# Transformer trunk: gated mixer, two feed-forward layers, windowed attention

A Trainium2 kernel in Tile, and a series of changes to it. Each change is traced through the code, then its result is given.

The kernel runs a gated mixer, a feed-forward layer, banded attention over eight head pairs and a second feed-forward layer on 1024 tokens of width 1024. Each operand of the main matrix products is split into a high and a residual F32R part, and TensorE sums products of those parts in PSUM. Sync-queue DMAs stream weights through the `w` pool, while ScalarE, VectorE and GpSimd scale, activate, normalise and split; `v` and the attention output pass through DRAM tiles. In attention, `att_steps` interleaves `scores`, `transposes` two items later and `values`, and the next pair's projections fill in between them. Dependencies between tile accesses and the slots of each tag order everything, and pools of a finished phase give their SBUF to the next one.

## The inputs

The reference program's inputs, by name, type and shape:

~~~text
x: float32 [1, 1024, 1024]
a_norm: float32 [1, 1024]
a_w_in: float32 [1, 1024, 4096]
a_sgu_norm: float32 [1, 2048]
a_w_spatial: float32 [1, 8, 128, 128]
a_b_spatial: float32 [1, 8, 128]
a_w_out: float32 [1, 2048, 1024]
kv_norm: float32 [1024]
w_kv: float32 [1024, 2048]
b_norm: float32 [1, 1024]
b_w_q: float32 [1, 1024, 1024]
b_rel_bias: float32 [1, 16, 513]
b_w_o: float32 [1, 1024, 1024]
ffn_norm: float32 [2, 1024]
ffn_w_gate_up: float32 [2, 1024, 5632]
ffn_w_down: float32 [2, 2816, 1024]
final_norm: float32 [1024]
~~~

## The kernel

This version passes the check below.

~~~python
from contextlib import ExitStack
import numpy as np
import concourse.bass as bass
import concourse.tile as tile
from concourse import mybir
from concourse.masks import make_identity
F32 = mybir.dt.float32
F32R = mybir.dt.float32r
I32 = mybir.dt.int32
AF = mybir.ActivationFunctionType
ALU = mybir.AluOpType
P = 128
D = 1024
S = 1024
KT = D // P
NTB = S // P
DFF_A = 2048
GA = 8
FF = 2816
FT = FF // P
NH = 16
HD = 64
NPAIR = NH // 2
WIN = 640
EPS = 1e-6
BIG = 3.0e38
MASK = 1.0e30
PBUFS = 5
FILL = 0.95
LAG = 2
HALF = (slice(0, 512), slice(512, 1024))
G_A, G_F0, G_F1, G_KV, G_B, G_FIN, G_SGU = 0, 8, 16, 24, 32, 40, 48
def _bc_mid(ap, n):
    return ap.rearrange("p (o c) -> p o c", o=1).broadcast_to([ap.shape[0], n, ap.shape[1]])
def _bc_last(ap, n):
    return ap.rearrange("p (c o) -> p c o", o=1).broadcast_to([ap.shape[0], ap.shape[1], n])
class Trunk:
    def __init__(self, tc, a, ctx):
        self.tc, self.nc, self.a, self.ctx = tc, tc.nc, a, ctx
        nc = self.nc
        cp = self.const = ctx.enter_context(tc.tile_pool(name="const", bufs=1))
        self.gv = cp.tile([P, 64], F32, name="gv")
        nc.sync.dma_start(self.gv, a["gv"])
        self.ident = cp.tile([P, P], F32, name="ident")
        make_identity(nc, self.ident)
        self.ones = cp.tile([P, P], F32, name="ones")
        nc.vector.memset(self.ones, 1.0)
        warm = cp.tile([P, 1], F32, name="warm")
        nc.scalar.activation(warm, self.ones[:, 0:1], AF.Gelu)
        self.hp = ctx.enter_context(tc.tile_pool(name="h", bufs=1))
        self.wp = ctx.enter_context(tc.tile_pool(name="w", bufs=1))
        self.wlist = []
        self.wnext = 0
        self.wq = []
        self.NW = 4
    def pool(self, stack, name, bufs, psum=False, dram=False):
        kw = {}
        if psum:
            kw["space"] = bass.MemoryType.PSUM
        if dram:
            kw["space"] = bass.MemoryType.DRAM
        else:
            kw["reuse_waits"] = "tile"
        return stack.enter_context(self.tc.tile_pool(name=name, bufs=bufs, **kw))
    def prep_w(self, parts=1):
        nc = self.nc
        if self.wnext >= len(self.wlist):
            return
        src, gain = self.wlist[self.wnext]
        self.wnext += 1
        raw = self.wp.tile([P, 1024], F32, name="wraw", bufs=2)
        w = 1024 // parts
        for i in range(parts):
            nc.sync.dma_start(raw[:, i * w:(i + 1) * w], src[:, i * w:(i + 1) * w])
        if gain is not None:
            r3 = raw.rearrange("p (k c) -> p k c", k=KT)
            nc.gpsimd.tensor_tensor(r3, r3, _bc_last(self.gv[:, gain:gain + KT], P), ALU.mult)
        hi = self.wp.tile([P, 1024], F32R, name="whi", bufs=self.NW)
        lo = self.wp.tile([P, 1024], F32R, name="wlo", bufs=self.NW)
        for i in range(parts):
            c = slice(i * w, (i + 1) * w)
            self.split(hi[:, c], lo[:, c], raw[:, c])
        self.wq.append((hi, lo))
    def take_w(self):
        return self.wq.pop(0)
    def split(self, hi, lo, src):
        self.nc.scalar.copy(hi, src)
        self.nc.vector.tensor_tensor(lo, src, hi.bitcast(F32), ALU.subtract)
    def h_tiles(self, k):
        hi = self.hp.tile([P, S], F32R, name=f"hhi{k}")
        lo = self.hp.tile([P, S], F32R, name=f"hlo{k}")
        return hi, lo
    def scaled_split(self, x_t, k, gain):
        nc = self.nc
        hi, lo = self.h_tiles(k)
        if gain is None:
            self.split(hi, lo, x_t)
        else:
            g = self.gv[:, gain + k:gain + k + 1]
            nc.scalar.activation(hi, x_t, AF.Copy, scale=g)
            nc.vector.scalar_tensor_tensor(lo, x_t, g, hi.bitcast(F32), ALU.mult, ALU.subtract)
        return hi, lo
    def square_add(self, pool, acc, src, first, eng=None):
        nc = self.nc
        eng = eng or nc.gpsimd
        for o in range(0, src.shape[1], 512):
            w = min(512, src.shape[1] - o)
            c = slice(o, o + w)
            if first:
                nc.scalar.activation(acc[:, c], src[:, c], AF.Square)
            else:
                sq = pool.tile([P, w], F32, name="sq", bufs=2)
                nc.scalar.activation(sq, src[:, c], AF.Square)
                eng.tensor_tensor(acc[:, c], acc[:, c], sq, ALU.add)
    def rsqrt(self, pool, out, total, n):
        nc = self.nc
        w = out.shape[1]
        ms = pool.tile([P, w], F32, name="ms", bufs=2)
        nc.vector.tensor_scalar(ms, total, 1.0 / n, EPS, ALU.mult, ALU.add)
        nc.vector.tensor_scalar(out.bitcast(I32), ms.bitcast(I32), -0.5, float(0x5F3759DF), ALU.mult, ALU.add)
        t = pool.tile([P, w], F32, name="nt", bufs=2)
        for _ in range(3):
            nc.vector.tensor_tensor(t, ms, out, ALU.mult)
            nc.vector.scalar_tensor_tensor(t, t, -0.5, out, ALU.mult, ALU.mult)
            nc.vector.scalar_tensor_tensor(out, t, 1.5, out, ALU.add, ALU.mult)
    def stats(self, pool, st, acc, rstd):
        nc = self.nc
        w = acc.shape[1] // P
        for n in range(w):
            nc.tensor.matmul(st[:, n:n + 1], acc[:, n * P:(n + 1) * P], self.ones[:, 0:1], start=True, stop=True)
        self.rsqrt(pool, rstd, st[:, 0:w], D)
    def broadcast(self, pool, bc, rstd, out):
        nc = self.nc
        w = rstd.shape[1]
        dg = pool.tile([P, w * P], F32, name="dg", bufs=1)
        nc.vector.tensor_tensor(
            dg.rearrange("p (n t) -> p n t", n=w), _bc_mid(self.ident, w), _bc_last(rstd, P), ALU.mult
        )
        nc.tensor.matmul(bc[:, 0:w * P], self.ones, dg, start=True, stop=True)
        if out is not None:
            nc.scalar.copy(out, bc[:, 0:w * P])
    def norm_input(self, pool, acc, x, gain):
        h = []
        for d in range(KT):
            h.append(self.scaled_split(x[d], d, gain))
            self.square_add(pool, acc, x[d], d == 0, self.nc.gpsimd if d < 6 else self.nc.vector)
        return h
    def mm_cols(self, ps, w, h, kts=None):
        nc = self.nc
        whi, wlo = w
        for kt in range(KT) if kts is None else kts:
            c = slice(kt * P, (kt + 1) * P)
            hhi, hlo = h[kt]
            for s in range(2):
                t = slice(s * 512, (s + 1) * 512)
                for i, (wt, ht) in enumerate(((whi, hhi), (whi, hlo), (wlo, hhi))):
                    nc.tensor.matmul(
                        ps[s], wt[:, c], ht[:, t],
                        start=(kt == 0 and i == 0), stop=(kt == KT - 1 and i == 2),
                    )
    def mm_rows(self, psum, name, ws, ys, x, d, t):
        nc = self.nc
        last = len(ws) - 1
        ps = psum.tile([P, 512], F32, name=name)
        o = ps[:, 0:t.stop - t.start]
        c = slice(d * P, (d + 1) * P)
        for j, ((whi, wlo), (yhi, ylo)) in enumerate(zip(ws, ys)):
            for i, (wt, yt) in enumerate(((whi, yhi), (whi, ylo), (wlo, yhi))):
                nc.tensor.matmul(o, wt[:, c], yt[:, t], start=(j == 0 and i == 0), stop=(j == last and i == 2))
        nc.vector.tensor_tensor(x[d][:, t], x[d][:, t], o, ALU.add)
    def rows_all(self, psum, name, ws, ys, x):
        for d in range(KT):
            for s in range(2):
                self.mm_rows(psum, name, ws, ys, x, d, HALF[s])
    def run(self, stop=None):
        a, nc = self.a, self.nc
        wl = self.wlist
        for t in range(16):
            wl.append((a["wv"][t], None))
        seq = []
        for c in range(16):
            seq.append(("wu", c))
            if c % 2 and c > 1:
                seq += [("wout", c - 3), ("wout", c - 2)]
        seq += [("wout", 14), ("wout", 15)]
        seq += self.ffn_order(0)
        for p in range(NPAIR):
            seq += [("wv_att", p), ("wk", p), ("wq", p)]
        seq += [("wo", t) for t in range(8)]
        seq += self.ffn_order(1)
        assert len(seq) == 32 + 2 * 3 * FT + 3 * NPAIR + 8
        gain = {"wk": G_KV, "wv_att": G_KV, "wq": G_B}
        for name, t in seq:
            wl.append((a[name][t], gain.get(name)))
        with ExitStack() as xs:
            self.ps8 = self.pool(xs, "ps8", 8, psum=True)
            xp = self.pool(xs, "x", 1)
            x = [xp.tile([P, S], F32, name=f"x{d}") for d in range(KT)]
            h = self.mixer_a(x, xp)
            if stop == "mixer":
                return self.dump(x)
            self.ffn(x, 0, xp)
            if stop == "ffn0":
                return self.dump(x)
            acc = self.const.tile([P, S], F32, name="rbc")
            h = self.norm_input(xp, acc, x, None)
        x = self.attention(h, acc)
        if stop == "att":
            return self.dump(x)
        self.ffn(x, 1, None)
        if stop == "ffn1":
            return self.dump(x)
    def dump(self, x):
        for d in range(KT):
            self.nc.sync.dma_start(self.a["out"][d], x[d])
    def ffn_order(self, layer):
        seq = []
        for f in range(0, FT, 2):
            seq += [(f"wg{layer}", f), (f"wup{layer}", f)]
            if f and not (layer == 1 and f == FT - 2):
                seq += [(f"wd{layer}", f - 2), (f"wd{layer}", f - 1)]
            seq += [(f"wg{layer}", f + 1), (f"wup{layer}", f + 1)]
        if layer == 1:
            seq += [(f"wd{layer}", FT - 4), (f"wd{layer}", FT - 3)]
        return seq + [(f"wd{layer}", FT - 2), (f"wd{layer}", FT - 1)]
    def mixer_a(self, x, xp):
        nc, a = self.nc, self.a
        with ExitStack() as st:
            dp = self.pool(st, "vdram", 1, dram=True)
            vd = dp.tile([GA, P, NTB, 256], F32, name="vd")
            cp = self.pool(st, "acst", 1)
            bbc = cp.tile([P, GA * P], F32, name="bbc")
            rstd = self.const.tile([P, NTB], F32, name="rstd")
            rstdv = cp.tile([P, NTB], F32, name="rstdv")
            ss = cp.tile([P, NTB, 4], F32, name="ss")
            psum = self.ps8
            wsr = cp.tile([P, GA, 2, P], F32R, name="wsr")
            acc = self.const.tile([P, S], F32, name="rbc")
            def bank():
                return psum.tile([P, 512], F32, name="ps")
            with ExitStack() as sv:
                tp = self.pool(sv, "avt", 1)
                ws = tp.tile([P, GA * P], F32, name="ws")
                h = [self.h_tiles(k) for k in range(KT)]
                def load_x(d, s):
                    t = HALF[s]
                    xt = x[d][:, t]
                    nc.scalar.dma_start(xt, a["xT"][d][:, t])
                    g = self.gv[:, G_A + d:G_A + d + 1]
                    hi, lo = h[d][0][:, t], h[d][1][:, t]
                    nc.scalar.activation(hi, xt, AF.Copy, scale=g)
                    nc.vector.scalar_tensor_tensor(lo, xt, g, hi.bitcast(F32), ALU.mult, ALU.subtract)
                    self.square_add(xp, acc[:, t], xt, d == 0)
                self.prep_w(2)
                for s in range(2):
                    for d in range(KT):
                        load_x(d, s)
                        if s == 0 and d in (0, 2, 4):
                            self.prep_w()
                nc.sync.dma_start(bbc, a["bsp"].partition_broadcast(P))
                wt = [self.take_w() for _ in range(4)]
                for fb in range(4):
                    for half in range(2):
                        ps = [bank() for _ in range(4)]
                        for kt in range(KT):
                            whi, wlo = wt[kt // 2]
                            c = slice((kt % 2) * 512, (kt % 2 + 1) * 512)
                            hhi, hlo = h[kt]
                            for tt in range(4):
                                n = half * 4 + tt
                                t = slice(n * P, (n + 1) * P)
                                nc.tensor.matmul(ps[tt], hhi[:, t], whi[:, c], start=(kt == 0), stop=False)
                                nc.tensor.matmul(ps[tt], hhi[:, t], wlo[:, c], start=False, stop=False)
                                nc.tensor.matmul(ps[tt], hlo[:, t], whi[:, c], start=False, stop=(kt == KT - 1))
                            if half == 1 and kt % 2:
                                self.prep_w()
                            if fb == 0 and kt == 5:
                                self.stats(tp, bank(), acc[:, HALF[half]], rstd[:, 4 * half:4 * half + 4])
                        if half == 1 and fb < 3:
                            wt = [self.take_w() for _ in range(4)]
                        for tt in range(4):
                            n = half * 4 + tt
                            vt = tp.tile([P, 512], F32, name="vt", bufs=4)
                            nc.scalar.activation(vt, ps[tt], AF.Gelu, scale=rstd[:, n:n + 1])
                            vsq = tp.tile([P, 512], F32, name="vsq", bufs=2)
                            nc.vector.tensor_tensor_reduce(
                                vsq, vt, vt, 1.0, 0.0, ALU.mult, ALU.add, ss[:, n, fb:fb + 1])
                            nc.sync.dma_start(vd[2 * fb:2 * fb + 2, :, n, :].rearrange("q p c -> p q c"),
                                              vt.rearrange("p (q c) -> p q c", q=2))
                        if fb == 0 and half == 1:
                            rbc = self.const.tile([P, S], F32, name="rbc")
                            for s in range(2):
                                self.broadcast(tp, bank(), rstd[:, 4 * s:4 * s + 4], rbc[:, HALF[s]])
                        if fb == 1 and half == 0:
                            nc.sync.dma_start(ws, a["wsT"])
                            for g in range(GA):
                                nc.vector.memset(ws[64:128, g * P:g * P + 64], 0.0)
                            self.split(wsr[:, :, 0, :], wsr[:, :, 1, :], ws.rearrange("p (g i) -> p g i", g=GA))
                sst = tp.tile([P, NTB], F32, name="sst")
                nc.vector.tensor_reduce(sst, ss, mybir.AxisListType.X, ALU.add)
                self.rsqrt(tp, rstdv, sst, DFF_A)
            with ExitStack() as su:
                up = self.pool(su, "upool", 1)
                yp = self.pool(su, "ypool", 1)
                ut, yt, vt, pm = {}, {}, {}, {}
                def prep_v(c, hf):
                    g, co = c // 2, (c % 2) * P
                    vr = up.tile([P, 4, P], F32, name="vr", bufs=2)
                    nc.sync.dma_start(vr, vd[g, :, hf * 4:hf * 4 + 4, co:co + P])
                    nc.vector.tensor_tensor(vr, vr, _bc_last(rstdv[:, hf * 4:hf * 4 + 4], P), ALU.mult)
                    vhi = up.tile([P, 4, P], F32R, name="vhi", bufs=2)
                    vlo = up.tile([P, 4, P], F32R, name="vlo", bufs=2)
                    self.split(vhi, vlo, vr)
                    vt[c, hf] = (vhi, vlo)
                def mix(c, n):
                    g, hf, m = c // 2, n // 4, n % 4
                    if n % 4 == 0:
                        pm["t"] = up.tile([P, 512], F32, name="mt", tag="t2", bufs=3)
                    if n % 2 == 0:
                        pm["ps"] = bank().rearrange("p (n e i) -> p n e i", n=2, e=2)
                    vhi, vlo = vt[c, hf]
                    ps, t = pm["ps"], pm["t"]
                    o = ps[:, n % 2]
                    nc.tensor.matmul(o, vhi[:, m, :], wsr[:, g], start=True, stop=False)
                    nc.tensor.matmul(o[:, 0, :], vlo[:, m, :], wsr[:, g, 0, :], start=False, stop=True)
                    if n % 2:
                        t2 = t[:, (m - 1) * P:(m + 1) * P].rearrange("p (n i) -> p n i", n=2)
                        gs = self.gv[:, G_SGU + c:G_SGU + c + 1]
                        nc.scalar.activation(t2, ps[:, :, 1, :], AF.Copy, scale=gs)
                        nc.gpsimd.tensor_tensor(t2, t2, _bc_mid(bbc[:, g * P:(g + 1) * P], 2), ALU.add)
                        nc.vector.scalar_tensor_tensor(t2, ps[:, :, 0, :], gs, t2, ALU.mult, ALU.add)
                    if n % 4 < 3:
                        return
                    if c + 1 < 16:
                        prep_v(c + 1, hf)
                    if hf == 0:
                        yt[c] = (yp.tile([P, S], F32R, name="yhi", bufs=3), yp.tile([P, S], F32R, name="ylo", bufs=3))
                    yhi, ylo = yt[c]
                    s = HALF[hf]
                    nc.vector.tensor_tensor(t, t, ut[c][:, s], ALU.mult)
                    self.split(yhi[:, s], ylo[:, s], t)
                def do_u(c):
                    ps = [bank(), bank()]
                    w = self.take_w()
                    for kt in range(KT):
                        self.mm_cols(ps, w, h, [kt])
                        if c:
                            mix(c - 1, kt)
                    self.prep_w()
                    u = up.tile([P, S], F32, name="u", bufs=2)
                    for s in range(2):
                        t = up.tile([P, 512], F32, name="ua", tag="t2", bufs=3)
                        nc.vector.tensor_tensor(t, ps[s], rbc[:, HALF[s]], ALU.mult)
                        nc.scalar.activation(u[:, HALF[s]], t, AF.Gelu)
                    ut[c] = u
                for hf in range(2):
                    prep_v(0, hf)
                for c in range(16):
                    do_u(c)
                    if c % 2 and c > 1:
                        ws2 = [self.take_w(), self.take_w()]
                        ys = [yt.pop(c - 3), yt.pop(c - 2)]
                        for d in range(KT):
                            if c == 15:
                                mix(15, d)
                            for s in range(2):
                                self.mm_rows(psum, "ps", ws2, ys, x, d, HALF[s])
                        self.prep_w()
                        self.prep_w()
                ws2 = [self.take_w(), self.take_w()]
                self.rows_late(psum, ws2, [yt.pop(14), yt.pop(15)], x)
                self.prep_w()
                self.prep_w()
        return h
    def rows_late(self, psum, ws, ys, x, tok=HALF, done=None):
        nc = self.nc
        units = [(d, t) for t in tok for d in range(KT)] if done else [(d, t) for d in range(KT) for t in tok]
        for b in range(0, len(units), 8):
            us = units[b:b + 8]
            ps = [psum.tile([P, 512], F32, name="ps") for _ in us]
            for j, ((whi, wlo), (yhi, ylo)) in enumerate(zip(ws, ys)):
                for (d, t), o in zip(us, ps):
                    c = slice(d * P, (d + 1) * P)
                    o = o[:, 0:t.stop - t.start]
                    for i, (wt, yt) in enumerate(((whi, yhi), (whi, ylo), (wlo, yhi))):
                        nc.tensor.matmul(o, wt[:, c], yt[:, t], start=(j == 0 and i == 0),
                                         stop=(j == len(ws) - 1 and i == 2))
                    if j == len(ws) - 1:
                        nc.vector.tensor_tensor(x[d][:, t], x[d][:, t], o, ALU.add)
                        if done:
                            done(d, t)
    def ffn(self, x, layer, sqp):
        nc, a = self.nc, self.a
        with ExitStack() as st:
            psum = self.ps8 if layer == 0 else self.pool(st, "psF", 8, psum=True)
            tp = self.pool(st, f"ft{layer}", 1)
            acc = self.const.tile([P, S], F32, name="rbc")
            rstd = self.const.tile([P, NTB], F32, name="rstd")
            if layer == 0:
                h = self.norm_input(sqp, acc, x, G_F0)
            else:
                h2 = self.pool(st, "h2", 1)
                old, self.hp = self.hp, h2
                h = self.norm_input(tp, acc, x, G_F1)
                self.hp = old
            yt = {}
            pend = {}
            def bank():
                return psum.tile([P, 512], F32, name="ps")
            def ytiles(f):
                if layer == 0:
                    return tp.tile([P, S], F32R, name="yhi", bufs=3), tp.tile([P, S], F32R, name="ylo", bufs=3)
                i = 2 * (f % 4)
                return (self.hp.tile([P, S], F32R, name=f"y{f}h", tag=f"hlo{i}"),
                        self.hp.tile([P, S], F32R, name=f"y{f}l", tag=f"hlo{i + 1}"))
            def proj(f, kind, mid=()):
                ps = [bank(), bank()]
                w = self.take_w()
                for kt in range(KT):
                    self.mm_cols(ps, w, h, [kt])
                    if kt in mid:
                        mid[kt]()
                self.prep_w()
                pend[kind, f] = ps
            def post(f, rbc):
                g, u = pend.pop(("g", f)), pend.pop(("u", f))
                yhi, ylo = ytiles(f)
                gs, us = [], []
                for s in range(2):
                    c = HALF[s]
                    t = tp.tile([P, 512], F32, name="ga", bufs=2)
                    nc.vector.tensor_tensor(t, g[s], rbc[:, c], ALU.mult)
                    gs.append(t)
                    b = tp.tile([P, 512], F32, name="ub", bufs=2)
                    nc.vector.tensor_tensor(b, u[s], rbc[:, c], ALU.mult)
                    us.append(b)
                for s in range(2):
                    c = HALF[s]
                    nc.scalar.activation(gs[s], gs[s], AF.Silu)
                    nc.vector.tensor_tensor(us[s], us[s], gs[s], ALU.mult)
                    self.split(yhi[:, c], ylo[:, c], us[s])
                yt[f] = (yhi, ylo)
            rbc = None
            for f in range(0, FT, 2):
                proj(f, "g")
                if f == 0:
                    rbc = self.const.tile([P, S], F32, name="rbc")
                    def spread():
                        for s in range(2):
                            self.broadcast(tp, bank(), rstd[:, 4 * s:4 * s + 4], rbc[:, HALF[s]])
                    proj(f, "u", {1: lambda: self.stats(tp, bank(), acc, rstd), 6: spread})
                else:
                    proj(f, "u")
                post(f, rbc)
                if f and not (layer == 1 and f == FT - 2):
                    ws2 = [self.take_w(), self.take_w()]
                    self.rows_all(psum, "ps", ws2, [yt.pop(f - 2), yt.pop(f - 1)], x)
                    self.prep_w()
                    self.prep_w()
                proj(f + 1, "g")
                proj(f + 1, "u")
                post(f + 1, rbc)
            if layer == 0:
                ws2 = [self.take_w(), self.take_w()]
                self.rows_late(psum, ws2, [yt.pop(FT - 2), yt.pop(FT - 1)], x)
                self.prep_w()
                self.prep_w()
                return
            ws4 = [self.take_w() for _ in range(4)]
            ys = [yt.pop(FT - 4 + i) for i in range(4)]
            parts = [slice(0, 512), slice(512, 768), slice(768, 1024)]
            accs, xgs = {}, {}
            def done(d, t):
                w = t.stop - t.start
                k = (t.start, d % 2)
                eng = nc.vector if d % 2 else nc.gpsimd
                if d < 2:
                    accs[k] = h2.tile([P, w], F32, name=f"facc{len(accs)}", tag=f"hlo{len(accs)}")
                self.square_add(tp, accs[k], x[d][:, t], d < 2, eng)
                for c in range(t.start, t.stop, 256):
                    k = (c, d // 4)
                    if d % 4 == 0:
                        xgs[k] = h2.tile([P, 4, 256], F32, name=f"xg{len(xgs)}", tag=f"hhi{len(xgs)}")
                    nc.scalar.activation(xgs[k][:, d % 4, :], x[d][:, c:c + 256], AF.Copy,
                                         scale=self.gv[:, G_FIN + d:G_FIN + d + 1])
            def finish(t):
                w = t.stop - t.start
                nb = w // P
                fr = tp.tile([P, nb], F32, name="fr", bufs=2)
                st = bank()
                for n in range(nb):
                    for e in range(2):
                        nc.tensor.matmul(st[:, n:n + 1], accs[t.start, e][:, n * P:(n + 1) * P], self.ones[:, 0:1],
                                         start=(e == 0), stop=(e == 1))
                self.rsqrt(tp, fr, st[:, 0:nb], D)
                yield
                bc = bank()
                self.broadcast(tp, bc, fr, None)
                for c in range(0, w, 256):
                    tok = slice(t.start + c, t.start + c + 256)
                    for q in range(2):
                        o = xgs[t.start + c, q]
                        nc.vector.tensor_tensor(o, o, _bc_mid(bc[:, c:c + 256], 4), ALU.mult)
                        nc.sync.dma_start(a["out"][4 * q:4 * q + 4, :, tok].rearrange("k p t -> p k t"), o)
                yield
            self.rows_late(psum, ws4, ys, x, (parts[0],), done)
            running = [finish(parts[0])]
            for t in parts[1:]:
                for d in range(KT):
                    self.mm_rows(psum, "ps", ws4, ys, x, d, t)
                    done(d, t)
                    if d in (2, 6):
                        next(running[-1])
                running.append(finish(t))
            for _ in running[-1]:
                pass
    def attention(self, h, acc):
        nc, a = self.nc, self.a
        with ExitStack() as st:
            dp = self.pool(st, "odram", 1, dram=True)
            od = dp.tile([NPAIR, P, S], F32, name="od")
            kq = self.pool(st, "kq", 1)
            pp = self.pool(st, "pp", 1)
            ps_s = self.pool(st, "pss", 1, psum=True)
            ps_t = self.pool(st, "pst", 1, psum=True)
            ps_pj = self.pool(st, "pspj", 3, psum=True)
            ps_o = self.pool(st, "pso", 1, psum=True)
            rstd = self.const.tile([P, NTB], F32, name="rstd")
            state = {}
            def norm():
                t = ps_t.tile([P, 1024], F32, name="pt")
                self.stats(pp, t, acc, rstd)
                t = ps_t.tile([P, 1024], F32, name="pt")
                state["rbc"] = self.const.tile([P, S], F32, name="rbc")
                for s in range(2):
                    self.broadcast(pp, t[:, HALF[s]], rstd[:, 4 * s:4 * s + 4], state["rbc"][:, HALF[s]])
            def proj_steps(p):
                cur = {}
                for kind in "vkq":
                    for kt in range(KT):
                        def step(kind=kind, kt=kt):
                            if kt == 0:
                                if p == 0 and kind == "k":
                                    t = ps_s.tile([P, 2, 512], F32, name="s")
                                    cur["ps"] = [t[:, 0, :], t[:, 1, :]]
                                else:
                                    cur["ps"] = [ps_pj.tile([P, 512], F32, name="pj") for _ in range(2)]
                                cur["w"] = self.take_w()
                            self.mm_cols(cur["ps"], cur["w"], h, [kt])
                            if p == 0 and kind == "v" and kt == 6:
                                norm()
                            if kt == KT - 1:
                                self.prep_w()
                                finish(p, kind, cur["ps"])
                        yield step
            def finish(p, kind, ps):
                f = kq.tile([P, S], F32, name="pf", bufs=1)
                rbc = state["rbc"]
                for s in range(2):
                    t = HALF[s]
                    if kind == "q":
                        nc.vector.scalar_tensor_tensor(f[:, t], ps[s], -(HD ** -0.5), rbc[:, t], ALU.mult, ALU.mult)
                    else:
                        nc.vector.tensor_tensor(f[:, t], ps[s], rbc[:, t], ALU.mult)
                if kind == "q":
                    qlo = kq.tile([P, S], F32R, name="qlo", bufs=2)
                    for j in range(2):
                        r, o = slice(64 * j, 64 * j + 64), slice(64 - 64 * j, 128 - 64 * j)
                        q = kq.tile([P, S], F32R, name="qd", bufs=3)
                        nc.scalar.copy(q[r], f[r])
                        nc.sync.dma_start(q[o].bitcast(F32), q[r].bitcast(F32))
                        nc.vector.tensor_tensor(qlo[r], f[r], q[r].bitcast(F32), ALU.subtract)
                        state[p, "q", j] = q
                    state[p, "qlo"] = qlo
                elif kind == "k":
                    for j in range(2):
                        r, o = slice(64 * j, 64 * j + 64), slice(64 - 64 * j, 128 - 64 * j)
                        k = kq.tile([P, S], F32R, name="kd", bufs=3)
                        nc.scalar.copy(k[r], f[r])
                        nc.vector.tensor_tensor(k[o], f[r], k[r].bitcast(F32), ALU.subtract)
                        state[p, "k", j] = k
                else:
                    vt = kq.tile([P, NTB, 2, P], F32R, name="vt", bufs=2)
                    tp = ps_t.tile([P, 1024], F32, name="pt")
                    for n in range(NTB):
                        nc.tensor.transpose(tp[:, n * P:(n + 1) * P], f[:, n * P:(n + 1) * P], self.ident)
                    t4 = tp.rearrange("p (n j d) -> p n j d", n=NTB, j=2)
                    for j in range(2):
                        nc.scalar.copy(vt[:, :, j, 0:64], t4[:, :, j, :])
                        nc.vector.tensor_tensor(vt[:, :, j, 64:128], t4[:, :, j, :], vt[:, :, j, 0:64].bitcast(F32),
                                                ALU.subtract)
                    state[p, "v"] = vt
            def load_bias(hd):
                nb = pp.tile([P, WIN], F32, name="nb", bufs=2)
                nc.sync.dma_start(nb, a["bias"][hd])
                nc.scalar.mul(nb, nb, -1.0)
                state["b", hd] = nb
            def scores(p, j, b):
                nk = min(b + 1, 5)
                nc_ = nk * P
                k0 = (b + 1 - nk) * P
                q, k, qlo = state[p, "q", j], state[p, "k", j], state[p, "qlo"]
                r = slice(64 * j, 64 * j + 64)
                qs = slice(b * P, (b + 1) * P)
                ps = ps_s.tile([P, 2, 512], F32, name="s")
                parts = 2 if nk == 5 else 1
                w = nc_ // parts
                for i in range(parts):
                    ks = slice(k0 + i * w, k0 + (i + 1) * w)
                    nc.tensor.matmul(ps[:, i, 0:w], q[:, qs], k[:, ks], start=True, stop=False)
                for i in range(parts):
                    ks = slice(k0 + i * w, k0 + (i + 1) * w)
                    nc.tensor.matmul(ps[:, i, 0:w], qlo[r, qs], k[r, ks], start=False, stop=True)
                pt = pp.tile([P, WIN], F32, name="p", bufs=PBUFS)
                mn = pp.tile([P, 1], F32, name="mn", bufs=4)
                nb = state["b", 2 * p + j]
                nc.vector.tensor_tensor_reduce(
                    pt[:, 0:nc_].rearrange("p (a b) -> p a b", a=parts), ps[:, 0:parts, 0:w],
                    nb[:, WIN - nc_:WIN].rearrange("p (a b) -> p a b", a=parts),
                    1.0, BIG, ALU.add, ALU.min, mn)
                sm = pp.tile([P, 1], F32, name="sm", bufs=4)
                nc.scalar.activation(pt[:, 0:nc_], pt[:, 0:nc_], AF.Exp, bias=mn, scale=-1.0, accum_out=sm)
                rc = pp.tile([P, 1], F32, name="rc", bufs=4)
                nc.vector.reciprocal(rc, sm)
                nc.vector.tensor_scalar(pt[:, 0:nc_], pt[:, 0:nc_], rc, None, ALU.mult)
                state["p", p, j, b] = pt
            def transposes(p, j, b):
                nk = min(b + 1, 5)
                pt = state.pop(("p", p, j, b))
                tp = ps_t.tile([P, 1024], F32, name="pt")
                for i in range(nk):
                    nc.tensor.transpose(tp[:, i * P:(i + 1) * P], pt[:, i * P:(i + 1) * P], self.ident)
                if b % 2 == 0:
                    state["t", p, j, b // 2] = (
                        pp.tile([P, 2 * WIN], F32R, name="thi", bufs=2), pp.tile([P, 2 * WIN], F32R, name="tlo", bufs=2))
                thi, tlo = state["t", p, j, b // 2]
                o = (b % 2) * WIN
                self.split(thi[:, o:o + nk * P], tlo[:, o:o + nk * P], tp[:, 0:nk * P])
            def values(p, j, u):
                b0, b1 = 2 * u, 2 * u + 1
                f0, f1 = max(0, b0 - 4), max(0, b1 - 4)
                vt = state[p, "v"]
                ts = state.pop(("t", p, j, u))
                po = ps_o.tile([P, 256], F32, name="po")
                jobs = []
                for kb in range(f1, b0 + 1):
                    j0, j1 = (kb - f0) * P, WIN + (kb - f1) * P
                    for t in ts:
                        v = t[:, j0:j0 + 2 * P].rearrange("p (a c) -> p a c", a=2)
                        v = bass.AP(v.tensor, v.offset, [list(v.ap[0]), [j1 - j0, 2], [1, P]])
                        jobs.append((kb, po.rearrange("p (a c) -> p a c", a=2), v))
                for t in ts:
                    if f0 < f1:
                        jobs.append((f0, po[:, 0:P], t[:, 0:P]))
                    c = WIN + (b1 - f1) * P
                    jobs.append((b1, po[:, P:2 * P], t[:, c:c + P]))
                for i, (kb, o, r) in enumerate(jobs):
                    nc.tensor.matmul(o, vt[:, kb, j, :], r, start=(i == 0), stop=(i == len(jobs) - 1))
                lo = pp.tile([64, 256], F32, name="olo", bufs=2)
                nc.scalar.copy(lo, po[64:128, :])
                ot = state[p, "o"]
                nc.vector.tensor_tensor(ot[64 * j:64 * j + 64, b0 * P:(b1 + 1) * P], po[0:64, :], lo, ALU.add)
            def att_steps(p):
                steps = []
                items = [(j, b) for j in range(2) for b in range(NTB)]
                n = len(items)
                def start():
                    state[p, "o"] = kq.tile([P, S], F32, name="o", bufs=1)
                    load_bias(2 * p)
                    load_bias(2 * p + 1)
                steps.append(start)
                for i in range(n + LAG + 1):
                    if i < n:
                        steps.append(lambda jb=items[i]: scores(p, *jb))
                    if 0 <= i - LAG < n:
                        steps.append(lambda jb=items[i - LAG]: transposes(p, *jb))
                    k = i - LAG - 1
                    if 0 <= k and items[k][1] % 2 == 1:
                        steps.append(lambda jb=items[k]: values(p, jb[0], jb[1] // 2))
                def end():
                    nc.sync.dma_start(od[p], state.pop((p, "o")))
                steps.append(end)
                return steps
            x = []
            def unsplit():
                for d in range(KT):
                    if d == 0:
                        t = kq.tile([P, S], F32, name="x0s", tag="qlo", bufs=2)
                    else:
                        t = self.hp.tile([P, S], F32, name=f"xb{d}", tag=f"hhi{d - 1}")
                    nc.gpsimd.tensor_tensor(t, h[d][0].bitcast(F32), h[d][1].bitcast(F32), ALU.add)
                    x.append(t)
                t = self.hp.tile([P, S], F32, name="xb0", tag=f"hhi{KT - 1}")
                nc.vector.tensor_copy(t, x[0])
                x[0] = t
            def out_steps(t):
                cur = {}
                def load():
                    cur["ys"] = []
                    for q in range(2):
                        o = kq.tile([P, S], F32, name="pf", bufs=1)
                        nc.sync.dma_start(o, od[t + q])
                        i = (2 * (t + q)) % 8
                        yhi = self.hp.tile([P, S], F32R, name=f"o{t + q}h", tag=f"hlo{i}")
                        ylo = self.hp.tile([P, S], F32R, name=f"o{t + q}l", tag=f"hlo{i + 1}")
                        self.split(yhi, ylo, o)
                        cur["ys"].append((yhi, ylo))
                    cur["ws"] = [self.take_w(), self.take_w()]
                yield load
                for d in range(KT):
                    for s in range(2):
                        yield lambda d=d, s=s: self.mm_rows(ps_pj, "pj", cur["ws"], cur["ys"], x, d, HALF[s])
                def end():
                    self.prep_w()
                    self.prep_w()
                yield end
            for s in proj_steps(0):
                s()
            for p in range(NPAIR):
                at = att_steps(p)
                if p + 1 < NPAIR:
                    fill = list(proj_steps(p + 1))
                else:
                    fill = [unsplit] + list(out_steps(0)) + list(out_steps(2))
                k = 0
                for i, s in enumerate(at):
                    s()
                    upto = min(len(fill), int((i + 1) * len(fill) / (len(at) * FILL)))
                    while k < upto:
                        fill[k]()
                        k += 1
            for t in (4, 6):
                for s in out_steps(t):
                    s()
        return x
def prepare(i):
    i = {k: np.ascontiguousarray(v) for k, v in i.items()}
    def cols(w):
        m = w.shape[1] // P
        return np.ascontiguousarray(w.reshape(KT, P, m, P).transpose(2, 1, 0, 3)).reshape(m, P, KT * P)
    def rows(w):
        return np.ascontiguousarray(w).reshape(w.shape[0] // P, P, D)
    o = {}
    o["xT"] = np.ascontiguousarray(i["x"][0].T).reshape(KT, P, S)
    win = i["a_w_in"][0]
    o["wv"] = np.ascontiguousarray(
        win[:, DFF_A:].reshape(4, 2, P, 4, 512).transpose(3, 0, 2, 1, 4)).reshape(16, P, 1024)
    o["wu"] = cols(win[:, :DFF_A])
    o["wout"] = rows(i["a_w_out"][0])
    for l in range(2):
        gu = i["ffn_w_gate_up"][l]
        o[f"wg{l}"] = cols(gu[:, :FF])
        o[f"wup{l}"] = cols(gu[:, FF:])
        o[f"wd{l}"] = rows(i["ffn_w_down"][l])
    o["wk"] = cols(i["w_kv"][:, :D])
    o["wv_att"] = cols(i["w_kv"][:, D:])
    o["wq"] = cols(i["b_w_q"][0])
    o["wo"] = rows(i["b_w_o"][0])
    gs = [i["a_norm"][0], i["ffn_norm"][0], i["ffn_norm"][1], i["kv_norm"], i["b_norm"][0], i["final_norm"],
          i["a_sgu_norm"][0]]
    o["gv"] = np.ascontiguousarray(np.concatenate([g.reshape(-1, P) for g in gs], 0).T)
    o["wsT"] = np.ascontiguousarray(i["a_w_spatial"][0].transpose(2, 0, 1)).reshape(P, GA * P)
    o["bsp"] = i["a_b_spatial"][0].reshape(GA * P)
    q = np.arange(P)[:, None]
    kk = np.arange(WIN)[None, :] - 512
    idx = np.clip(q - kk, -256, 256) + 256
    bias = i["b_rel_bias"][0][:, idx]
    band = np.where(q < 64, kk < 64, kk >= -448)
    o["bias"] = np.where(band[None], bias, np.float32(-MASK))
    return o
_OUT = (KT, P, S)
def kernel(**inputs):
    import concourse.bacc as _bacc
    from concourse.bass_utils import run_bass_kernel_spmd as _run
    nc = _bacc.Bacc("TRN2", target_bir_lowering=False, num_devices=1)
    arrays = prepare(inputs)
    a = {k: nc.dram_tensor(k, v.shape, mybir.dt.from_np(v.dtype), kind="ExternalInput").ap() for k, v in arrays.items()}
    a["out"] = nc.dram_tensor("out", _OUT, F32, kind="ExternalOutput").ap()
    with tile.TileContext(nc) as tc, ExitStack() as ctx:
        Trunk(tc, a, ctx).run()
    r = _run(nc, [arrays], core_ids=[0])
    got = r.results[0]["out"].reshape(D, S)
    return np.ascontiguousarray(got.T).reshape(1, S, D)
~~~

## The check

Each version is built for the chip and then run in the instruction-level simulator with its race detector on. The run must end, and the outputs must be finite and agree with the reference within bounds. A version can fail by a data race (a PSUM bank conflict among them), a semaphore race, a deadlock, NaN or inf, wrong values, a read of memory that it has not written, or a refusal by the build. The simulator fills memory that was never written with NaN and refuses most reads of bytes that still belong to an earlier tile. Tile gives a tile its slot at its first write; tiles of one tag take their slots in the order in which the code first writes them, while other ready work may be reordered; a deadlock over slots is found when the kernel is built.

## Change 1, to the kernel above

~~~diff
--- before.py
+++ after.py
@@ -25,7 +25,7 @@
 EPS = 1e-6
 BIG = 3.0e38
 MASK = 1.0e30
-PBUFS = 5
+PBUFS = 4
 FILL = 0.95
 LAG = 2
 HALF = (slice(0, 512), slice(512, 1024))
@@ -47,6 +47,15 @@
         nc.vector.memset(self.ones, 1.0)
         warm = cp.tile([P, 1], F32, name="warm")
         nc.scalar.activation(warm, self.ones[:, 0:1], AF.Gelu)
+        self.rstdv = cp.tile([P, NTB], F32, name="rstdv")
+        self.ss = cp.tile([P, NTB, 4], F32, name="ss")
+        self.sst = cp.tile([P, NTB], F32, name="sst")
+        for name in ("ms", "nt", "fr"):
+            for _ in range(2):
+                cp.tile([P, NTB], F32, name=name, bufs=2)
+        cp.tile([P, NTB], F32, name="rstd")
+        cp.tile([P, S], F32, name="rbc")
+        cp.tile([P, 32], F32, name="pad")
         self.hp = ctx.enter_context(tc.tile_pool(name="h", bufs=1))
         self.wp = ctx.enter_context(tc.tile_pool(name="w", bufs=1))
         self.wlist = []
@@ -115,10 +124,10 @@
     def rsqrt(self, pool, out, total, n):
         nc = self.nc
         w = out.shape[1]
-        ms = pool.tile([P, w], F32, name="ms", bufs=2)
+        ms = self.const.tile([P, w], F32, name="ms", bufs=2)
         nc.vector.tensor_scalar(ms, total, 1.0 / n, EPS, ALU.mult, ALU.add)
         nc.vector.tensor_scalar(out.bitcast(I32), ms.bitcast(I32), -0.5, float(0x5F3759DF), ALU.mult, ALU.add)
-        t = pool.tile([P, w], F32, name="nt", bufs=2)
+        t = self.const.tile([P, w], F32, name="nt", bufs=2)
         for _ in range(3):
             nc.vector.tensor_tensor(t, ms, out, ALU.mult)
             nc.vector.scalar_tensor_tensor(t, t, -0.5, out, ALU.mult, ALU.mult)
@@ -129,10 +138,11 @@
         for n in range(w):
             nc.tensor.matmul(st[:, n:n + 1], acc[:, n * P:(n + 1) * P], self.ones[:, 0:1], start=True, stop=True)
         self.rsqrt(pool, rstd, st[:, 0:w], D)
-    def broadcast(self, pool, bc, rstd, out):
+    def broadcast(self, pool, bc, rstd, out, tag=None):
         nc = self.nc
         w = rstd.shape[1]
-        dg = pool.tile([P, w * P], F32, name="dg", bufs=1)
+        tag, bufs = tag or ("dg", 1)
+        dg = pool.tile([P, w * P], F32, name="dg", tag=tag, bufs=bufs)
         nc.vector.tensor_tensor(
             dg.rearrange("p (n t) -> p n t", n=w), _bc_mid(self.ident, w), _bc_last(rstd, P), ALU.mult
         )
@@ -231,8 +241,7 @@
             cp = self.pool(st, "acst", 1)
             bbc = cp.tile([P, GA * P], F32, name="bbc")
             rstd = self.const.tile([P, NTB], F32, name="rstd")
-            rstdv = cp.tile([P, NTB], F32, name="rstdv")
-            ss = cp.tile([P, NTB, 4], F32, name="ss")
+            rstdv, ss = self.rstdv, self.ss
             psum = self.ps8
             wsr = cp.tile([P, GA, 2, P], F32R, name="wsr")
             acc = self.const.tile([P, S], F32, name="rbc")
@@ -296,7 +305,7 @@
                             for g in range(GA):
                                 nc.vector.memset(ws[64:128, g * P:g * P + 64], 0.0)
                             self.split(wsr[:, :, 0, :], wsr[:, :, 1, :], ws.rearrange("p (g i) -> p g i", g=GA))
-                sst = tp.tile([P, NTB], F32, name="sst")
+                sst = self.sst
                 nc.vector.tensor_reduce(sst, ss, mybir.AxisListType.X, ALU.add)
                 self.rsqrt(tp, rstdv, sst, DFF_A)
             with ExitStack() as su:
@@ -533,7 +542,8 @@
                 t = ps_t.tile([P, 1024], F32, name="pt")
                 state["rbc"] = self.const.tile([P, S], F32, name="rbc")
                 for s in range(2):
-                    self.broadcast(pp, t[:, HALF[s]], rstd[:, 4 * s:4 * s + 4], state["rbc"][:, HALF[s]])
+                    self.broadcast(pp, t[:, HALF[s]], rstd[:, 4 * s:4 * s + 4], state["rbc"][:, HALF[s]],
+                                   ("p", PBUFS))
             def proj_steps(p):
                 cur = {}
                 for kind in "vkq":
@@ -563,15 +573,16 @@
                     else:
                         nc.vector.tensor_tensor(f[:, t], ps[s], rbc[:, t], ALU.mult)
                 if kind == "q":
-                    qlo = kq.tile([P, S], F32R, name="qlo", bufs=2)
                     for j in range(2):
                         r, o = slice(64 * j, 64 * j + 64), slice(64 - 64 * j, 128 - 64 * j)
                         q = kq.tile([P, S], F32R, name="qd", bufs=3)
+                        qlo = kq.tile([P, S], F32R, name="qlo", bufs=3)
                         nc.scalar.copy(q[r], f[r])
                         nc.sync.dma_start(q[o].bitcast(F32), q[r].bitcast(F32))
                         nc.vector.tensor_tensor(qlo[r], f[r], q[r].bitcast(F32), ALU.subtract)
+                        nc.sync.dma_start(qlo[o].bitcast(F32), qlo[r].bitcast(F32))
                         state[p, "q", j] = q
-                    state[p, "qlo"] = qlo
+                        state[p, "qlo", j] = qlo
                 elif kind == "k":
                     for j in range(2):
                         r, o = slice(64 * j, 64 * j + 64), slice(64 - 64 * j, 128 - 64 * j)
@@ -599,8 +610,7 @@
                 nk = min(b + 1, 5)
                 nc_ = nk * P
                 k0 = (b + 1 - nk) * P
-                q, k, qlo = state[p, "q", j], state[p, "k", j], state[p, "qlo"]
-                r = slice(64 * j, 64 * j + 64)
+                q, k, qlo = state[p, "q", j], state[p, "k", j], state[p, "qlo", j]
                 qs = slice(b * P, (b + 1) * P)
                 ps = ps_s.tile([P, 2, 512], F32, name="s")
                 parts = 2 if nk == 5 else 1
@@ -610,7 +620,7 @@
                     nc.tensor.matmul(ps[:, i, 0:w], q[:, qs], k[:, ks], start=True, stop=False)
                 for i in range(parts):
                     ks = slice(k0 + i * w, k0 + (i + 1) * w)
-                    nc.tensor.matmul(ps[:, i, 0:w], qlo[r, qs], k[r, ks], start=False, stop=True)
+                    nc.tensor.matmul(ps[:, i, 0:w], qlo[:, qs], k[:, ks], start=False, stop=True)
                 pt = pp.tile([P, WIN], F32, name="p", bufs=PBUFS)
                 mn = pp.tile([P, 1], F32, name="mn", bufs=4)
                 nb = state["b", 2 * p + j]
@@ -685,7 +695,7 @@
             def unsplit():
                 for d in range(KT):
                     if d == 0:
-                        t = kq.tile([P, S], F32, name="x0s", tag="qlo", bufs=2)
+                        t = kq.tile([P, S], F32, name="x0s", tag="qlo", bufs=3)
                     else:
                         t = self.hp.tile([P, S], F32, name=f"xb{d}", tag=f"hhi{d - 1}")
                     nc.gpsimd.tensor_tensor(t, h[d][0].bitcast(F32), h[d][1].bitcast(F32), ALU.add)
~~~

This moves the small statistics tiles into the `const` pool, gives `dg` the `p` tag in attention, cuts `PBUFS` to 4, and keeps one `qlo` tile per head with both halves filled. Two things are to be checked: whether the four `p` slots cover `dg` and every tile awaiting `transposes`, and whether `qlo[:, qs]` against `k[:, ks]` reads only written rows and sums the intended products.

`norm` takes `dg` twice, inside `proj_steps(0)` and before any `scores`. Each `dg` is 2 KiB in a `p` slot of 640 × 4 = 2,560 bytes, declared with the same `PBUFS`, and the matmul in `broadcast` reads it last. After that, `att_steps` codes `scores` of item i before `transposes` of item i − 2. When item i's `pt` is first written, items i − 2 and i − 1 still wait, which makes three live tiles; item i − 4 had its `transposes` two rounds earlier. Four slots cover this. `const` 5.8, `h` 64, `w` 40, `kq` 60 and `pp` 37.4 sum to 207.2 KiB, the mixer's second half (`x` 36, `acst` 12, `upool` 26 and `ypool` 24 over the first three) to 207.8, and the Trainium skill's page "SBUF — State Buffer" gives about 208.

VectorE writes `qlo[r]` and the DMA copies it to `qlo[o]`, so all 128 rows are written. `k[r]` holds the high part and `k[o]` the residual, while `q` repeats its high part. The matmuls add qhi·khi + qhi·klo and qlo·khi + qlo·klo, each product once. The next pair's `finish` of kind "q" is the last entry of `fill`, reached after the current pair's last `scores`, so three slots serve both pairs. The last pair's two `qlo` tiles leave the third slot to `x0s`.

Verdict: it passes the check.

Result: the version passed the check.

## Change 2, on top of change 1

~~~diff
--- before.py
+++ after.py
@@ -25,7 +25,7 @@
 EPS = 1e-6
 BIG = 3.0e38
 MASK = 1.0e30
-PBUFS = 4
+PBUFS = 5
 FILL = 0.95
 LAG = 2
 HALF = (slice(0, 512), slice(512, 1024))
@@ -495,7 +495,7 @@
             def finish(t):
                 w = t.stop - t.start
                 nb = w // P
-                fr = tp.tile([P, nb], F32, name="fr", bufs=2)
+                fr = self.const.tile([P, nb], F32, name="fr", bufs=2)
                 st = bank()
                 for n in range(nb):
                     for e in range(2):
@@ -536,6 +536,7 @@
             ps_o = self.pool(st, "pso", 1, psum=True)
             rstd = self.const.tile([P, NTB], F32, name="rstd")
             state = {}
+            pp.tile([P, 32], F32, name="pad")
             def norm():
                 t = ps_t.tile([P, 1024], F32, name="pt")
                 self.stats(pp, t, acc, rstd)
~~~

This raises `PBUFS` back to 5, takes `fr` in `finish` from the `const` pool, and declares a 32-column `pad` tile in `pp`. Two things are to be checked: whether the attention pools, with five `p` slots and three `qlo` slots, fit in SBUF beside the pools still open, and whether each `fr` keeps its slot in `const` until its `broadcast` has read it.

With `PBUFS = 5`, tag `p` takes 5 × 2,560 bytes = 12.5 KiB. Beside it `pp` holds `nb` 5, `thi` and `tlo` 20, `olo` 2, the four slots each of `mn`, `sm` and `rc` 0.375, and `pad` 0.125 KiB; a declared tile counts in its pool's size even if nothing writes it. Open below it are `const` 5.8, `h` 64, `w` 40 and `kq`: `pf` 4, three `qlo` 12, `qd` 12, `kd` 12, `vt` 16 and `o` 4, together 60 KiB. The sum is 209.8 KiB. The Trainium skill's page "SBUF — State Buffer" leaves about 208 of 224 KiB after the DMA scratch. `x` and `ft0` are already closed, so no further space comes free, and `pp`, opened after `kq`, cannot be placed.

`finish` runs to its `broadcast` at `d` 6 of the following part, before the next `fr` is written, and the last part's `finish` is drained at the end. One `fr` is live on two slots, so that place holds. The build refuses the attention pools.

Verdict: the build refuses it.

Result: the version was refused by the build.

~~~text
ValueError: Not enough space for pool "pp" with 40 kb per partition, max_allocated=0 in MemoryType.SB. There was 38.03125 kb per partition left
  Pool allocated at kernel.py:73
  line 790, in kernel: with tile.TileContext(nc) as tc, ExitStack() as ctx:
~~~

## Change 3, on top of change 1

~~~diff
--- before.py
+++ after.py
@@ -47,15 +47,6 @@
         nc.vector.memset(self.ones, 1.0)
         warm = cp.tile([P, 1], F32, name="warm")
         nc.scalar.activation(warm, self.ones[:, 0:1], AF.Gelu)
-        self.rstdv = cp.tile([P, NTB], F32, name="rstdv")
-        self.ss = cp.tile([P, NTB, 4], F32, name="ss")
-        self.sst = cp.tile([P, NTB], F32, name="sst")
-        for name in ("ms", "nt", "fr"):
-            for _ in range(2):
-                cp.tile([P, NTB], F32, name=name, bufs=2)
-        cp.tile([P, NTB], F32, name="rstd")
-        cp.tile([P, S], F32, name="rbc")
-        cp.tile([P, 32], F32, name="pad")
         self.hp = ctx.enter_context(tc.tile_pool(name="h", bufs=1))
         self.wp = ctx.enter_context(tc.tile_pool(name="w", bufs=1))
         self.wlist = []
@@ -124,10 +115,10 @@
     def rsqrt(self, pool, out, total, n):
         nc = self.nc
         w = out.shape[1]
-        ms = self.const.tile([P, w], F32, name="ms", bufs=2)
+        ms = pool.tile([P, w], F32, name="ms", bufs=2)
         nc.vector.tensor_scalar(ms, total, 1.0 / n, EPS, ALU.mult, ALU.add)
         nc.vector.tensor_scalar(out.bitcast(I32), ms.bitcast(I32), -0.5, float(0x5F3759DF), ALU.mult, ALU.add)
-        t = self.const.tile([P, w], F32, name="nt", bufs=2)
+        t = pool.tile([P, w], F32, name="nt", bufs=2)
         for _ in range(3):
             nc.vector.tensor_tensor(t, ms, out, ALU.mult)
             nc.vector.scalar_tensor_tensor(t, t, -0.5, out, ALU.mult, ALU.mult)
@@ -241,7 +232,8 @@
             cp = self.pool(st, "acst", 1)
             bbc = cp.tile([P, GA * P], F32, name="bbc")
             rstd = self.const.tile([P, NTB], F32, name="rstd")
-            rstdv, ss = self.rstdv, self.ss
+            rstdv = cp.tile([P, NTB], F32, name="rstdv")
+            ss = cp.tile([P, NTB, 4], F32, name="ss")
             psum = self.ps8
             wsr = cp.tile([P, GA, 2, P], F32R, name="wsr")
             acc = self.const.tile([P, S], F32, name="rbc")
@@ -305,7 +297,7 @@
                             for g in range(GA):
                                 nc.vector.memset(ws[64:128, g * P:g * P + 64], 0.0)
                             self.split(wsr[:, :, 0, :], wsr[:, :, 1, :], ws.rearrange("p (g i) -> p g i", g=GA))
-                sst = self.sst
+                sst = tp.tile([P, NTB], F32, name="sst")
                 nc.vector.tensor_reduce(sst, ss, mybir.AxisListType.X, ALU.add)
                 self.rsqrt(tp, rstdv, sst, DFF_A)
             with ExitStack() as su:
~~~

This returns `rstdv`, `ss`, `sst` and the `rsqrt` temporaries `ms` and `nt` to the phase pools and drops the early `const` declarations. Two things are to be checked: whether each phase's pools, with the `ms` and `nt` slots in `pp` and three `qlo` slots, fit in SBUF, and whether `sst` and `rstdv` stay allocated until their last readers.

Attention has `const` 5.3 KiB (`rbc` 4, `ident` and `ones` 1, the small tiles 0.3), `h` 64, `w` 40, `kq` 60 with three `qlo` slots, and `pp` 37.5, in which two `ms` and two `nt` slots of 32 bytes make 0.125. The sum is 206.8 KiB of about 208. In the mixer's second half `x` 36, `acst` 12.2, `upool` 26 and `ypool` 24 lie above the first three pools, which gives 207.5. The feed-forward phases need 179.4 and 187.5 KiB. Every phase fits.

`sst` comes from `avt`. Its writer `tensor_reduce` and its only reader, the first `tensor_scalar` of `rsqrt`, both stand inside the `sv` block, where `avt` is open. `rstdv` comes from `acst`, which `st` keeps open through the `su` block, so it outlives every `prep_v` that multiplies by it. `ms` and `nt` are read only inside the `rsqrt` call that takes them, and each such call gets a phase pool that is still open.

Verdict: it passes the check.

Result: the version passed the check.

## Change 4, on top of change 1

~~~diff
--- before.py
+++ after.py
@@ -495,7 +495,7 @@
             def finish(t):
                 w = t.stop - t.start
                 nb = w // P
-                fr = tp.tile([P, nb], F32, name="fr", bufs=2)
+                fr = self.const.tile([P, nb], F32, name="fr", bufs=2)
                 st = bank()
                 for n in range(nb):
                     for e in range(2):
@@ -536,6 +536,7 @@
             ps_o = self.pool(st, "pso", 1, psum=True)
             rstd = self.const.tile([P, NTB], F32, name="rstd")
             state = {}
+            pp.tile([P, 32], F32, name="pad")
             def norm():
                 t = ps_t.tile([P, 1024], F32, name="pt")
                 self.stats(pp, t, acc, rstd)
~~~

This takes `fr` in `finish` from the `const` pool instead of `tp` and declares a 32-column `pad` tile in `pp` that nothing uses. Two things are to be checked: whether the two `fr` slots in `const` hold each value from `rsqrt` until its `broadcast`, and whether the unwritten `pad` tile leaves the attention pools within SBUF and their other tiles' slots undisturbed.

`parts` has three entries, so `finish` takes three `fr` tiles over two slots. Part 0's `finish` runs `rsqrt` at `d` 2 and `broadcast` at `d` 6 of part 1's loop; part 1's runs at the same points of part 2's loop; part 2's is drained by the last `for`. The only reader after `rsqrt` is the `tensor_tensor` that builds `dg`, and it is coded before the next `fr` is written. One `fr` is live at a time, and the third reuses the slot of part 0's, already read. The early `fr` declarations in `const` are never written and hold no slot.

`pad` in `pp` is 32 × 4 = 128 bytes and has its own tag, so it takes no slot from `p`, `nb`, `thi` or any other tag. It does enlarge the pool, from 37.375 to 37.5 KiB. `const` already counts two `fr` slots and stays at 5.8. With `h` 64, `w` 40 and `kq` 60 the total is 207.3 KiB of about 208, so the attention pools fit.

Verdict: it passes the check.

Result: the version passed the check.

## Change 5, to the kernel above

~~~diff
--- before.py
+++ after.py
@@ -486,7 +486,7 @@
             def finish(t):
                 w = t.stop - t.start
                 nb = w // P
-                fr = tp.tile([P, nb], F32, name="fr", bufs=2)
+                fr = self.const.tile([P, nb], F32, name="fr", bufs=2)
                 st = bank()
                 for n in range(nb):
                     for e in range(2):
@@ -527,6 +527,7 @@
             ps_o = self.pool(st, "pso", 1, psum=True)
             rstd = self.const.tile([P, NTB], F32, name="rstd")
             state = {}
+            pp.tile([P, 32], F32, name="pad")
             def norm():
                 t = ps_t.tile([P, 1024], F32, name="pt")
                 self.stats(pp, t, acc, rstd)
~~~

This takes `fr` in `finish` from the `const` pool, where that tag was not used before, and declares an unused 32-column `pad` tile in `pp`. Two things are to be checked: whether `const` and `pp` with these additions still fit in SBUF beside the pools open with them, and whether each `fr` keeps its slot until its `broadcast` has read it.

`const` holds 5.3 KiB, and two `fr` slots of 32 bytes raise it by 0.06. `pp` has `dg` 2, `ms` and `nt` 0.125, `nb` 5, five `p` slots 12.5, `mn`, `sm` and `rc` 0.375, `thi` and `tlo` 20, and `olo` 2; the 128-byte `pad` brings it to 42.1 KiB. With `h` 64, `w` 40 and `kq` 56, where `qlo` has two slots, attention comes to 207.5 KiB. The mixer's second half, with `x` 36, `acst` 12.2, `upool` 26 and `ypool` 24, also comes to 207.5. The Trainium skill's page "SBUF — State Buffer" gives about 208, so both phases fit.

Three `fr` tiles use the two slots. Each `finish` writes its `fr` through `rsqrt`, yields, and on the next step reads it in `broadcast`; both steps, at `d` 2 and `d` 6, lie within the following part's loop, and the last generator is drained alone. Each read is therefore coded before the next `fr` is written, and the slot that the third tile takes already has its reader behind it.

Verdict: it passes the check.

Result: the version passed the check.

## Change 6, on top of change 4

~~~diff
--- before.py
+++ after.py
@@ -581,9 +581,8 @@
                         nc.scalar.copy(q[r], f[r])
                         nc.sync.dma_start(q[o].bitcast(F32), q[r].bitcast(F32))
                         nc.vector.tensor_tensor(qlo[r], f[r], q[r].bitcast(F32), ALU.subtract)
-                        nc.sync.dma_start(qlo[o].bitcast(F32), qlo[r].bitcast(F32))
                         state[p, "q", j] = q
-                        state[p, "qlo", j] = qlo
+                    state[p, "qlo"] = qlo
                 elif kind == "k":
                     for j in range(2):
                         r, o = slice(64 * j, 64 * j + 64), slice(64 - 64 * j, 128 - 64 * j)
@@ -611,7 +610,8 @@
                 nk = min(b + 1, 5)
                 nc_ = nk * P
                 k0 = (b + 1 - nk) * P
-                q, k, qlo = state[p, "q", j], state[p, "k", j], state[p, "qlo", j]
+                q, k, qlo = state[p, "q", j], state[p, "k", j], state[p, "qlo"]
+                r = slice(64 * j, 64 * j + 64)
                 qs = slice(b * P, (b + 1) * P)
                 ps = ps_s.tile([P, 2, 512], F32, name="s")
                 parts = 2 if nk == 5 else 1
~~~

This removes the DMA that fills the other half of `qlo`, stores one `qlo` per pair after the head loop, and defines `r` in `scores`. Two things are to be checked: whether the tile in `state[p, "qlo"]` holds the residual of the head that `scores` handles for each `j`, and whether every row that `qlo[:, qs]` feeds to the second matmul has been written.

The loop takes a fresh `qlo` for each j, and VectorE writes only `qlo[r]`: rows 0 to 63 for j = 0, rows 64 to 127 for j = 1. `state[p, "qlo"] = qlo` now stands after the loop and keeps the j = 1 tile. `scores` for j = 0 therefore gets head 1's residual, and rows 64 to 127 would meet `k[o]`, head 0's residual of k. The products for head 0 are wrong, a fault that shows only when outputs are compared.

The second matmul in `scores` still reads `qlo[:, qs]` against `k[:, ks]`, all 128 rows; the new `r` is used nowhere. With the DMA into `qlo[o]` gone, no instruction writes rows 0 to 63 of the kept tile. Attention fills 207.3 of about 208 KiB, so its pools must lie over space that the closed `x` and `ft0` pools used, and those rows still belong to an earlier tile. The first `scores`, pair 0, j = 0, b = 0, reads them, and that read of `qlo` is refused before any output exists.

Verdict: it reads memory that it has not written, or goes out of bounds.

Result: the version read memory that it had not written, or went out of bounds.

~~~text
RuntimeError: Attempt to read data for sbuf tensor qlo_9272 (id: 915) accessed memory that's potentially conflicting with
  - ylo_8773 (line 421, 
~~~
